# A change to a kernel

A Trainium2 kernel in Tile for eight cores. Each change is traced through the code before it is run; then its result is given, and at the end why.

## The inputs

From the reference program:

~~~python
D_MODEL = 2048
BATCH = 1
SEQ = 512
DEPTH = 1
SGU_WIDTH = D_MODEL // 2
SGU_CHUNK = 128
SGU_GROUPS = 8
SGU_GROUP_DIM = SGU_WIDTH // SGU_GROUPS
HY_WIDTH = D_MODEL // 2
HY_ORDER = 2
HY_SHORT = 3
HY_EMB = 33
HY_BANDS = (HY_EMB - 1) // 2
HY_FILTER_HIDDEN = 64
HY_DIRS = 2
HY_DECAY_TARGET = 1e-2
HY_FAST_DECAY = 0.3
HY_SLOW_DECAY = 1.5
HY_FILTER_INIT_SCALE = 0.05
N_BRANCHES = 2
D_FF = 4 * D_MODEL
IN_WIDTH = 2 * SGU_WIDTH + (HY_ORDER + 1) * HY_WIDTH + N_BRANCHES * D_MODEL
N_MOD = 6
DEEPNORM_ALPHA = (2.0 * DEPTH) ** 0.25
DEEPNORM_BETA = (8.0 * DEPTH) ** -0.25
LN_EPS = 1e-5
kernel_name = "hybrid_gmlp_hyena_deepnorm_adaln_block"
~~~

The reference program's inputs, by name, type and shape, before any split over the cores:

~~~text
x: bfloat16 [1, 512, 2048]
c: bfloat16 [1, 2048]
w_ada: bfloat16 [1, 2048, 12288]
b_ada: bfloat16 [1, 12288]
w_in: bfloat16 [1, 2048, 9216]
b_in: bfloat16 [1, 9216]
sgu_ln_g: bfloat16 [1, 1024]
sgu_ln_b: bfloat16 [1, 1024]
sgu_w: bfloat16 [1, 8, 128, 128]
sgu_b: bfloat16 [1, 8, 128]
hy_conv_w: bfloat16 [1, 3, 3072]
hy_conv_b: bfloat16 [1, 3072]
hy_w1: bfloat16 [1, 33, 64]
hy_b1: bfloat16 [1, 64]
hy_w2: bfloat16 [1, 64, 64]
hy_b2: bfloat16 [1, 64]
hy_freq: bfloat16 [1, 64]
hy_w3: bfloat16 [1, 64, 4096]
hy_skip: bfloat16 [1, 2, 1024]
w_branch_a: bfloat16 [1, 1024, 2048]
w_branch_b: bfloat16 [1, 1024, 2048]
w_o: bfloat16 [1, 2048, 2048]
b_o: bfloat16 [1, 2048]
ln1_g: bfloat16 [1, 2048]
ln1_b: bfloat16 [1, 2048]
w_m1: bfloat16 [1, 2048, 8192]
b_m1: bfloat16 [1, 8192]
w_m2: bfloat16 [1, 8192, 2048]
b_m2: bfloat16 [1, 2048]
ln2_g: bfloat16 [1, 2048]
ln2_b: bfloat16 [1, 2048]
~~~

## The kernel

This version passes the check below. Parts that the changes do not touch are left out, as marked.

~~~python
import math
import ml_dtypes
import numpy as np
import concourse.bass as bass
import concourse.tile as tile
from concourse import mybir
BF = mybir.dt.bfloat16
F32 = mybir.dt.float32
ACT = mybir.ActivationFunctionType
ALU = mybir.AluOpType
AX = mybir.AxisListType
GROUPS = [list(range(8))]
AXES = ("core_a", "core_b", "hbm")
L = 512
ALPHA = 2.0 ** 0.25
EPS = 1e-5
# ... lines 17 to 38 left out
def _split3(a):
    a = a.astype(np.float32)
    hi = a.astype(ml_dtypes.bfloat16)
    r = a - hi.astype(np.float32)
    mid = r.astype(ml_dtypes.bfloat16)
    lo = (r - mid.astype(np.float32)).astype(ml_dtypes.bfloat16)
# ... lines 45 to 47 left out
def _constants():
# ... lines 49 to 51 left out
    half = 2 * np.pi / 1024 * np.outer(t + 0.5, k + 0.5)
    full = 2 * np.pi / 1024 * np.outer(t, k + 0.5)
    dft = np.stack([_tiles(np.cos(half)), _tiles(np.sin(half))], 1).astype(bf)
    kdft = np.stack([_tiles(np.cos(full)), _tiles(-np.sin(full))], 1).astype(bf)
    tl = np.linspace(0.0, 1.0, L, dtype=np.float32)[:, None]
    omega = (2.0 * math.pi * np.arange(L, dtype=np.float32)[:, None] / L).astype(np.float32)
    bands = np.linspace(1e-4, 15, 16, dtype=np.float32)[None, :]
    feats = np.concatenate([tl, np.cos(bands * omega), -np.sin(bands * omega)], -1).astype(np.float32)
    feats = np.stack([p.T for p in _split3(feats)], 1)
    lo, hi = math.log(1e-2) / 1.5, math.log(1e-2) / 0.3
    deltas = np.abs(np.linspace(lo, hi, 1024, dtype=np.float32))
    win = (np.exp(-tl * deltas) / 512.0).astype(bf)
    eye = np.eye(128, dtype=np.float32)
# ... lines 65 to 76 stand in the diff
        def acc(name):
            return pp.tile([128, 512], F32, name=name, tag="acc", bufs=3)
        def ch(name):
            return pp.tile([128, 512], F32, name=name, tag="ch", bufs=3)
        turn = [0]
        def any_acc(name):
            turn[0] += 1
            return (acc, ch)[turn[0] % 2](name)
        def sm(name, shape=(128, 512), dt=F32):
            return pp.tile(list(shape), dt, name=name, tag="sm", bufs=2)
        def block(outs_, n, name):
# ... lines 88 to 93 stand in the diff
                send(cc, 0, dst, src, cc.shared_outs[0], pat)
        crow = T([2, 128], BF, "crow")
        s.dma_start(out=crow[:], in_=I["c"][0, :].rearrange("(a b) -> a b", b=128))
        xt = T([128, 4, 256], BF, "xt", tag="z0")
        s.dma_start(out=xt[:], in_=I["x"][0].rearrange("(n p) d -> p n d", p=128))
        badar = T([96, 128], BF, "badar")
        s.dma_start(out=badar[:], in_=I["b_ada"][0, :].rearrange("(a b) -> a b", b=128))
        eye = T([128, 128], BF, "eye")
        dma(out=eye[:], in_=K["eye"][:, :])
        wada1 = T([128, 2, 4096], BF, "wada1", tag="RD")
# ... lines 104 to 119 stand in the diff
        win = wina[:, 0:16 * 640].rearrange("p (k g c) -> p k g c", k=16, c=128)
        wgt = wina[:, 16 * 640:16 * 1152].rearrange("p (g k c) -> p g k c", g=2, c=256)
        wiv = I["w_in"][0]
        w5 = wiv[:, 0:5120].rearrange("d (g c) -> d g c", c=1024)
        w4 = wiv[:, 5120:9216].rearrange("(k p) (g c) -> p g k c", p=128, c=2048)
        KS = [2 * r + j for j in range(2) for r in range(8)]
        def load_win(k):
            dma(out=win[:, k], in_=w5[k * 128:(k + 1) * 128, :, bass.ds(pid * 128, 128)])
        for k in KS[:5]:
            load_win(k)
        w3 = T([64, 4, 128], BF, "w3", tag="a1")
        dma(out=w3[:], in_=I["hy_w3"][0].rearrange("h (g c) -> h g c", c=1024)[:, :, bass.ds(pid * 128, 128)])
        wind = T([128, 4, 128], BF, "wind", tag="a2")
        dma(out=wind[:], in_=K["win"][:, :].rearrange("(n p) c -> p n c", p=128)[:, :, bass.ds(pid * 128, 128)])
        skr = T([1, 2, 128], BF, "skr")
        dma(out=skr[:], in_=I["hy_skip"][:, :, :])
        ct = T([128, 16384], BF, "ct")
        xall = ct[:, 0:8192].rearrange("p (r j f) -> p r j f", r=8, j=2)
        wo = ct[:, 8192:12288].rearrange("p (k c) -> p k c", c=256)
        gt = ct[:, 12288:14336].rearrange("p (n a c) -> p n a c", n=4, c=128)
# ... lines 140 to 142 left out
        dft = et[:, 4096:8192].rearrange("p (i n f) -> p i n f", i=2, n=4)
# ... lines 144 to 146 left out
        xto = T([128, 2, 512], BF, "xto")
        for j in range(2):
            p = sm(f"pxt{j}", (128, 512), BF)
            for n in range(4):
                pe.transpose(p[:, n * 128:(n + 1) * 128], xt[:, n, j * 128:(j + 1) * 128], eye[:])
            v.tensor_copy(xto[:, j, :], p[:])
        pc = sm("pc", (128, 2), BF)
        pe.transpose(pc[:, 0:2], crow[:], eye[0:2, 0:2])
# ... lines 155 to 164 stand in the diff
            v.tensor_copy(part[:], pm[:, 0:n])
            return part
# ... lines 167 to 177 stand in the diff
            send(cc, 0, mala[:], mpa[:], so[0], "R p f -> S p R f")
            for j in range(2):
                send(cc, 1 + j, xall[:, :, j, :], xto[:, j, :], xall[:, :, j, :], "R p f -> S p R f")
# ... lines 181 to 201 stand in the diff
        small.append(lambda: dma(out=lbrb[:], in_=I["sgu_ln_b"][:, :]))
        sbrb = T([1, 128], BF, "sbrb")
        small.append(lambda: dma(out=sbrb[:], in_=I["sgu_b"][0]))
        for k in KS[5:]:
            load_win(k)
            if small:
                small.pop(0)()
        dma(out=kdft, in_=K["kdft"][:, :, :, :])
        dma(out=dft, in_=K["dft"][:, :, :, :])
        for g in range(2):
            for q in range(2):
                dma(out=wgt[:, g, 8 * q:8 * q + 8, :], in_=w4[:, g, 8 * q:8 * q + 8, bass.ds(pid * 256, 256)])
                if small:
                    small.pop(0)()
        while small:
            small.pop(0)()
        lrow = T([32, 128], BF, "lrow")
        dma(out=lrow[0:16, :], in_=I["ln1_g"][0, :].rearrange("(a b) -> a b", b=128))
# ... lines 220 to 242 stand in the diff
            return y
# ... lines 244 to 383 stand in the diff
        vm2 = T([128, 4], F32, "vm2")
        v.tensor_tensor(vm2[:], vs[:, 0:4], vs[:, 0:4], ALU.mult)
        v.tensor_tensor(vm2[:], vs[:, 4:8], vm2[:], ALU.subtract)
        vr = T([128, 4], F32, "vr")
        v.tensor_scalar(vm2[:], vm2[:], EPS, None, ALU.add)
        s.activation(vm2[:], vm2[:], ACT.Sqrt)
        v.reciprocal(vr[:], vm2[:])
# ... lines 391 to 441 stand in the diff
                p = acc(f"pa{h}{j}")
# ... lines 443 to 449 stand in the diff
                for j in range(2):
                    mix = T([128, 256], BF, f"mix{h}{j}", tag=f"b{2 * h + j}")
                    p = ch(f"pbh{h}{j}")
                    for k in range(8):
                        pe.matmul(p[:, 0:256], wbb[:, k, j * 128:(j + 1) * 128], yall[1][:, k, hs], start=(k == 0), stop=(k == 7))
                    tb = T([128, 256], F32, f"tb{j}", tag=("a2", "a4")[j])
                    v.tensor_tensor(tb[:], p[:, 0:256], gates[1][j][:, hs], ALU.mult)
                    v.tensor_tensor(mix[:], tb[:], ta[:, j, hs], ALU.add)
# ... lines 458 to 488 stand in the diff
                st = T([1, 2, 512], BF, f"st{h}")
# ... lines 490 to 501 stand in the diff
        rstd = T([128, 512], F32, "rstd", tag="z1")
        std = T([128, 512], F32, "std", tag="z2")
        var = T([128, 512], F32, "var", tag="q0")
        gb = T([128, 8, 2], F32, "gb")
# ... lines 506 to 570 stand in the diff
            for n in range(4):
                p = any_acc(f"pm2{n}")
                fo = fall[n // 2][:, :, :, (n % 2) * 128:(n % 2) * 128 + 128]
# ... lines 574 to 579 stand in the diff
                v.scalar_tensor_tensor(r2[:], p[:, 0:256], rst2[:, n:n + 1], g2b[:], ALU.mult, ALU.mult)
                v.tensor_tensor(r2[:], r2[:], base[:, n, :], ALU.add)
                v.tensor_reduce(s2[:, 0:1], r2[:], AX.X, ALU.add)
                s.activation(r2s[:], r2[:], ACT.Square, accum_out=s2[:, 1:2])
                send(cc, n, sall[:, n], s2[:], sall[:, n], "R p f -> S p R f")
                m2 = T([128, 4], F32, f"m2_{n % 2}")
                v.tensor_reduce(m2[:, 0:2], sall[:, n].rearrange("p r f -> p f r"), AX.X, ALU.add)
                v.tensor_scalar(m2[:, 0:2], m2[:, 0:2], 1.0 / 2048.0, None, ALU.mult)
                v.tensor_tensor(m2[:, 2:3], m2[:, 0:1], m2[:, 0:1], ALU.mult)
                v.tensor_tensor(m2[:, 2:3], m2[:, 1:2], m2[:, 2:3], ALU.subtract)
                v.tensor_scalar(m2[:, 2:3], m2[:, 2:3], EPS, None, ALU.add)
                s.activation(m2[:, 2:3], m2[:, 2:3], ACT.Sqrt)
                v.reciprocal(m2[:, 3:4], m2[:, 2:3])
                v.scalar_tensor_tensor(r2[:], r2[:], m2[:, 0:1], l2r[:, 0, :], ALU.subtract, ALU.mult)
                yo = T([128, 256], BF, f"yo{n % 2}", tag=f"b{2 + n % 2}")
                v.scalar_tensor_tensor(yo[:], r2[:], m2[:, 3:4], l2r[:, 1, :], ALU.mult, ALU.add)
                send(cc, 4 + n, oall[:, n], yo[:], oall[:, n], "R p f -> S p R f")
                dma(out=out[0][n * 128:(n + 1) * 128, :], in_=oall[:, n].rearrange("p r c -> p (r c)"))
~~~

## The check

Each version is built for the chip and then run in the instruction-level simulator with its race detector on. The run must end, and the outputs must be finite and agree with the reference within bounds. A version can fail by a data race, a semaphore race, a deadlock, NaN or inf, wrong values, a read of memory that it has not written, or a refusal by the build. The simulator fills memory that was never written with NaN and refuses most reads of bytes that still belong to an earlier tile. Tile gives a tile its slot at its first write; tiles of one tag take their slots in the order in which the code first writes them, while other ready work may be reordered; a deadlock over slots is found when the kernel is built. The race detector takes semaphore waits and drains, with what follows from them, as order. Queue order serves between TensorE's matmuls and transposes, except in the row-tile case below; on another engine it does not order a compute instruction's write after an earlier compute instruction's read, whatever the distance. It also counts as data races, when nothing orders them, two engines on one PSUM bank and 32-partition quadrant, reads included; two matmuls from different row tiles of one tiling mode into one bank and quadrant; and two Pool instructions in which different Q7 cores both read or both write the same 16 partitions, the cores being counted from each operand's start partition. A wait on an engine's compute instruction covers its earlier compute instructions. Most reads of SBUF or PSUM bytes last written under another tensor's name are refused, padding included.

## Change 1, to the kernel above

~~~diff
--- before.py
+++ after.py
@@ -65,12 +65,23 @@
     return dict(dft=dft, kdft=kdft, feats=np.ascontiguousarray(feats), win=win, eye=eye.astype(bf))
 def kernel(tc, ins, outs):
     nc = tc.nc
-    v, s, pe = nc.vector, nc.scalar, nc.tensor
+    class Ordered:
+        def __init__(self, eng, names):
+            self.eng, self.names = eng, names
+        def __getattr__(self, n):
+            f = getattr(self.eng, n)
+            if n not in self.names:
+                return f
+            return lambda *a, **k: tc.keep_in_program_order(f(*a, **k))
+    v = Ordered(nc.vector, ("tensor_copy", "tensor_tensor", "tensor_scalar", "scalar_tensor_tensor", "tensor_reduce",
+                            "reciprocal", "memset"))
+    s = Ordered(nc.scalar, ("activation", "copy", "dma_start"))
+    pe = Ordered(nc.tensor, ("matmul", "transpose"))
     K = {n: nc.inline_tensor(a, name="const_" + n) for n, a in _constants().items()}
     I = {n: a for n, a in ins.items()}
     out = outs[0]
     pid = nc.sync.partition_id()
-    dma = nc.sync.dma_start
+    dma = Ordered(nc.sync, ("dma_start",)).dma_start
     with tc.sbuf_pool(name="sb", bufs=1) as sb, tc.psum_pool(name="ps", bufs=1) as pp:
         def T(shape, dt=F32, name=None, tag=None):
             return sb.tile(list(shape), dt, name=name, tag=tag or name)
@@ -88,6 +99,7 @@
             return tc.collective(replica_groups=GROUPS, shared_outs=outs_, sems=n, stream=name)
         def send(cc, i, dst, src, sync, pat):
             inc = cc.remote_dma_broadcast_einops(dst, src, remote_sem=cc.sems[i], repeat=pat)
+            tc.keep_in_program_order(cc.last_trigger)
             cc.wait_inc(cc.sems[i], inc, acquire=[sync])
         def xchg(dst, src, pat, name):
             with block([dst], 1, name) as cc:
@@ -104,16 +116,16 @@
         wav = I["w_ada"][0].rearrange("(j p) c -> p j c", p=128)
         for i in range(4):
             dma(out=wada1[:, :, i * 1024:(i + 1) * 1024], in_=wav[:, :, i * 1024:(i + 1) * 1024])
-        NB = 40
-        rows = T([NB, 128], BF, "rows")
+        rowsa = T([21, 128], BF, "rowsa")
+        rowsb = T([15, 128], BF, "rowsb")
+        rowsf = T([3, 64], BF, "rowsf")
         bv = I["b_in"][0, :]
         feats = T([33, 3, 512], BF, "feats", tag="SZ")
         dma(out=feats[:], in_=K["feats"][:, :, :])
         w1 = T([33, 64], BF, "w1")
         dma(out=w1[:], in_=I["hy_w1"][0])
-        v.memset(rows[:], 0.0)
-        for j, n in ((37, "hy_b1"), (38, "hy_b2"), (39, "hy_freq")):
-            dma(out=rows[j:j + 1, 0:64], in_=I[n][:, :])
+        for j, n in enumerate(("hy_b1", "hy_b2", "hy_freq")):
+            dma(out=rowsf[j:j + 1, :], in_=I[n][:, :])
         w2r = T([64, 64], BF, "w2r")
         dma(out=w2r[:], in_=I["hy_w2"][0])
         wina = T([128, 16 * 1152], BF, "wina", tag="RB")
@@ -155,10 +167,12 @@
         csil = T([128, 2], BF, "csil")
         s.activation(csil[:], pc[:, 0:2], ACT.Silu)
         mods = T([128, 96], F32, "mods")
-        def modpart(lo, hi, wsl, nm):
+        def modpart(lo, hi, wsl, nm, mid=(-1, None)):
             n = hi - lo
             pm = sm("pm" + nm)
             for q in range(n):
+                if q == mid[0]:
+                    mid[1]()
                 for j in range(2):
                     pe.matmul(pm[:, q:q + 1], wsl(j, q), csil[:, j:j + 1], start=(j == 0), stop=(j == 1))
             part = T([128, n], F32, "mpart" + nm)
@@ -167,11 +181,12 @@
         def modsum(al, lo, hi):
             v.tensor_reduce(mods[:, lo:hi], al.rearrange("p r f -> p f r"), AX.X, ALU.add)
             v.tensor_tensor(mods[:, lo:hi], mods[:, lo:hi], badc[:, lo:hi], ALU.add)
-        mpa = modpart(0, 32, lambda j, q: wada1[:, j, q * 128:(q + 1) * 128], "a")
         pb = sm("pb", (128, 96), BF)
-        pe.transpose(pb[:], badar[:], eye[0:96, 0:96])
         badc = T([128, 96], F32, "badc")
-        v.tensor_copy(badc[:], pb[:])
+        def bias():
+            pe.transpose(pb[:], badar[:], eye[0:96, 0:96])
+            v.tensor_copy(badc[:], pb[:])
+        mpa = modpart(0, 32, lambda j, q: wada1[:, j, q * 128:(q + 1) * 128], "a", (24, bias))
         mala = T([128, 8, 32], F32, "mala", tag="mal")
         with block([mala[:], xall], 3, "in") as cc:
             so = cc.shared_outs
@@ -181,21 +196,21 @@
         v.tensor_copy(win[0:1, 10:16:2, 0, 0:1], mpa[0:1, 0:3].unsqueeze(2))
         v.tensor_copy(win[0:1, 1:16:2, 0, 0:1], mpa[0:1, 0:8].unsqueeze(2))
         small = []
-        small.append(lambda: dma(out=rows[0:5, :], in_=bv[0:5120].rearrange("(g c) -> g c", c=1024)[:, bass.ds(pid * 128, 128)]))
+        small.append(lambda: dma(out=rowsa[0:5, :], in_=bv[0:5120].rearrange("(g c) -> g c", c=1024)[:, bass.ds(pid * 128, 128)]))
         for t in range(3):
-            small.append(lambda t=t: dma(out=rows[9 + 3 * t:12 + 3 * t, :],
+            small.append(lambda t=t: dma(out=rowsa[9 + 3 * t:12 + 3 * t, :],
                          in_=I["hy_conv_w"][0, t, :].rearrange("(g c) -> g c", c=1024)[:, bass.ds(pid * 128, 128)]))
-        small.append(lambda: dma(out=rows[18:21, :], in_=I["hy_conv_b"][0, :].rearrange("(g c) -> g c", c=1024)[:, bass.ds(pid * 128, 128)]))
+        small.append(lambda: dma(out=rowsa[18:21, :], in_=I["hy_conv_b"][0, :].rearrange("(g c) -> g c", c=1024)[:, bass.ds(pid * 128, 128)]))
         vbr = T([1, 128], BF, "vbr")
         small.append(lambda: dma(out=vbr[:], in_=bv[1024:2048][bass.ds(pid * 128, 128)].unsqueeze(0)))
         for g in range(2):
-            small.append(lambda g=g: dma(out=rows[5 + 2 * g:7 + 2 * g, :],
+            small.append(lambda g=g: dma(out=rowsa[5 + 2 * g:7 + 2 * g, :],
                          in_=bv[5120 + 2048 * g:7168 + 2048 * g][bass.ds(pid * 256, 256)].rearrange("(a b) -> a b", b=128)))
-        small.append(lambda: dma(out=rows[21:22, :], in_=I["sgu_ln_g"][:, :]))
-        small.append(lambda: dma(out=rows[22:24, :], in_=I["b_o"][0, :].rearrange("(a b) -> a b", b=128)))
+        small.append(lambda: dma(out=rowsb[0:1, :], in_=I["sgu_ln_g"][:, :]))
+        small.append(lambda: dma(out=rowsb[1:3, :], in_=I["b_o"][0, :].rearrange("(a b) -> a b", b=128)))
         for j, n in ((24, "ln1_g"), (26, "ln1_b")):
-            small.append(lambda j=j, n=n: dma(out=rows[j:j + 2, :], in_=I[n][0, bass.ds(pid * 256, 256)].rearrange("(a b) -> a b", b=128)))
-        small.append(lambda: dma(out=rows[28:36, :], in_=I["b_m1"][0, :].rearrange("(a b) -> a b", b=128)))
+            small.append(lambda j=j, n=n: dma(out=rowsb[j - 21:j - 19, :], in_=I[n][0, bass.ds(pid * 256, 256)].rearrange("(a b) -> a b", b=128)))
+        small.append(lambda: dma(out=rowsb[7:15, :], in_=I["b_m1"][0, :].rearrange("(a b) -> a b", b=128)))
         sgw = T([128, 128], BF, "sgw")
         small.append(lambda: dma(out=sgw[:], in_=I["sgu_w"][0, 0]))
         lbrb = T([1, 128], BF, "lbrb")
@@ -220,23 +235,25 @@
         dma(out=lrow[16:32, :], in_=I["ln1_b"][0, :].rearrange("(a b) -> a b", b=128))
         dma(out=wba, in_=I["w_branch_a"][0].rearrange("(k p) c -> p k c", p=128))
         dma(out=wbb, in_=I["w_branch_b"][0].rearrange("(k p) c -> p k c", p=128))
-        wada2 = T([128, 2, 8192], BF, "wada2", tag="RA")
-        for i in range(4):
-            dma(out=wada2[:, :, i * 2048:(i + 1) * 2048], in_=wav[:, :, 4096 + i * 2048:6144 + i * 2048])
-        dma(out=wo, in_=I["w_o"][0].rearrange("(k p) c -> p k c", p=128))
+        rt = T([128, 16384], BF, "rt")
+        wada2 = rt[:].rearrange("p (b j c) -> p b j c", b=4, j=2)
+        wm1 = rt[:].rearrange("p (b k c) -> p b k c", b=4, k=16)
         l2r = T([128, 3, 256], BF, "l2r")
-        for j, n in enumerate(("ln2_g", "ln2_b", "b_m2")):
-            dma(out=l2r[:, j, :], in_=I[n][:, :].to_broadcast([128, 256]))
-        pr0 = sm("pr0", (128, NB), BF)
-        pe.transpose(pr0[:, 0:8], rows[32:40, :], eye[32:40, 32:40])
-        col0 = T([128, 8], F32, "col0")
-        v.tensor_copy(col0[:], pr0[:, 0:8])
+        def load_late():
+            for i in range(4):
+                dma(out=wada2[:, i], in_=wav[:, :, 4096 + i * 2048:6144 + i * 2048])
+            for j, n in enumerate(("ln2_g", "ln2_b", "b_m2")):
+                dma(out=l2r[:, j, :], in_=I[n][:, :].to_broadcast([128, 256]))
+        pr0 = sm("pr0", (128, 4), BF)
+        pe.transpose(pr0[0:64, 0:3], rowsf[:], eye[0:3, 0:3])
+        col0 = T([64, 3], F32, "col0")
+        v.tensor_copy(col0[:], pr0[0:64, 0:3])
+        fb = T([64, 3], F32, "fb")
+        v.tensor_scalar(fb[:, 2:3], col0[:, 2:3], 1.0 / (2 * math.pi), None, ALU.mult)
+        v.tensor_scalar(fb[:, 0:2], col0[:, 0:2], fb[:, 2:3], None, ALU.mult)
         def sin_layer(p_in, b, nm):
-            y = T([64, 512], F32, "sy" + nm, tag="q" + str(int(nm) - 1))
-            fb = T([64, 2], F32, "sfb" + nm)
-            v.tensor_scalar(fb[:, 0:1], col0[0:64, 7:8], 1.0 / (2 * math.pi), None, ALU.mult)
-            v.tensor_tensor(fb[:, 1:2], fb[:, 0:1], col0[0:64, b:b + 1], ALU.mult)
-            v.tensor_scalar(y[:], p_in, fb[:, 0:1], fb[:, 1:2], ALU.mult, ALU.add)
+            y = T([64, 512], F32, "sy" + nm, tag=f"q{b}")
+            v.tensor_scalar(y[:], p_in, fb[:, 2:3], fb[:, b:b + 1], ALU.mult, ALU.add)
             n = T([64, 512], F32, "sn" + nm, tag="q2")
             v.tensor_scalar(n[:], y[:], MAGIC, MAGIC, ALU.add, ALU.subtract)
             v.tensor_tensor(y[:], y[:], n[:], ALU.subtract)
@@ -244,140 +261,181 @@
         p1 = sm("p1")
         for i in range(3):
             pe.matmul(p1[0:64, :], w1[:], feats[:, i, :], start=(i == 0), stop=(i == 2))
-        y1 = sin_layer(p1[0:64, :], 5, "1")
+        y1 = sin_layer(p1[0:64, :], 0, "1")
         h1 = T([64, 512], F32, "h1", tag="q4")
         s.activation(h1[:], y1[:], ACT.Sin, scale=6.283185)
         w2 = T([64, 64], F32, "w2")
         v.tensor_copy(w2[:], w2r[:])
-        p2 = sm("p2")
-        pe.matmul(p2[0:64, :], w2[:], h1[:], start=True, stop=True)
-        y2 = sin_layer(p2[0:64, :], 6, "2")
-        h2f = T([64, 512], BF, "h2f", tag="a4")
-        s.activation(h2f[:], y2[:], ACT.Sin, scale=6.283185)
-        w3p = T([64, 2, 2, 128], BF, "w3p", tag="a3")
-        v.tensor_tensor(w3p[:, 0], w3[:, 0:2], w3[:, 2:4], ALU.add)
-        v.tensor_tensor(w3p[:, 1], w3[:, 0:2], w3[:, 2:4], ALU.subtract)
         modsum(mala[:], 0, 32)
         sc1p = T([128, 16], F32, "sc1p")
         v.tensor_scalar(sc1p[:], mods[:, 16:32], 1.0, None, ALU.add)
         xf = xall.rearrange("p r j f -> p (r j) f")
-        for k in KS:
+        def modulate(i):
+            k = KS[i]
             v.tensor_scalar(xf[:, k, :], xf[:, k, :], sc1p[:, k:k + 1], mods[:, k:k + 1], ALU.mult, ALU.add)
-        for n in range(4):
-            p = sm(f"pg{n}")
-            pe.matmul(p[:], h2f[:, n * 128:(n + 1) * 128], w3p[:].rearrange("h a b c -> h (a b c)"), start=True, stop=True)
-            v.tensor_tensor(gt[:, n], p[:].rearrange("p (a c) -> p a c", c=128),
-                            wind[:, n, :].unsqueeze(1).to_broadcast([128, 4, 128]), ALU.mult)
-        v.scalar_tensor_tensor(gt[0:1, 0, 0:2, :], skr[:], 1.0 / 512.0, gt[0:1, 0, 0:2, :], ALU.mult, ALU.add)
         ones = T([128, 128], BF, "ones")
         v.memset(ones[:], 1.0)
+        onesf = T([1, 128], F32, "onesf")
+        v.memset(onesf[:], 1.0)
         pacc = {g: (ch if g > 1 else acc)(f"pin{g}") for g in range(5)}
-        for i, k in enumerate(KS):
+        def inproj(i):
+            k = KS[i]
             for g in (2, 3, 4, 0):
                 pe.matmul(pacc[g][:], win[:, k, g, :], xf[:, k, :], start=(i == 0), stop=(i == 15))
             for n in range(4):
                 pe.matmul(pacc[1][:, n * 128:(n + 1) * 128], xf[:, k, n * 128:(n + 1) * 128], win[:, k, 1, :],
                           start=(i == 0 and n == 0), stop=False, skip_group_check=True)
+        for i in range(3):
+            modulate(i)
+        p2 = sm("p2")
+        pe.matmul(p2[0:64, :], w2[:], h1[:], start=True, stop=True)
+        y2 = sin_layer(p2[0:64, :], 1, "2")
+        h2f = T([64, 512], BF, "h2f", tag="a4")
+        s.activation(h2f[:], y2[:], ACT.Sin, scale=6.283185)
+        for i in range(3, 8):
+            modulate(i)
+        w3p = T([64, 2, 2, 128], BF, "w3p", tag="a3")
+        for i in range(6):
+            inproj(i)
+        v.tensor_tensor(w3p[:, 0], w3[:, 0:2], w3[:, 2:4], ALU.add)
+        v.tensor_tensor(w3p[:, 1], w3[:, 0:2], w3[:, 2:4], ALU.subtract)
+        def filt(n):
+            p = sm(f"pg{n}")
+            pe.matmul(p[:], h2f[:, n * 128:(n + 1) * 128], w3p[:].rearrange("h a b c -> h (a b c)"), start=True, stop=True)
+            v.tensor_tensor(gt[:, n], p[:].rearrange("p (a c) -> p a c", c=128),
+                            wind[:, n, :].unsqueeze(1).to_broadcast([128, 4, 128]), ALU.mult)
+            if n == 0:
+                v.scalar_tensor_tensor(gt[0:1, 0, 0:2, :], skr[:], 1.0 / 512.0, gt[0:1, 0, 0:2, :], ALU.mult, ALU.add)
+        for i in range(6, 16):
+            if i >= 8:
+                modulate(i)
+            inproj(i)
+            if i in (8, 9, 10, 11):
+                filt(i - 8)
+            if i == 13:
+                cola = T([128, 21], F32, "cola")
+                pra = sm("pra", (128, 21), BF)
+                pe.transpose(pra[:], rowsa[:], eye[0:21, 0:21])
+                v.tensor_copy(cola[:], pra[:])
         for n in range(4):
             pe.matmul(pacc[1][:, n * 128:(n + 1) * 128], ones[0:1, :], vbr[:], start=False, stop=(n == 3), skip_group_check=True)
-        prow = sm("prow", (128, NB), BF)
-        pe.transpose(prow[:, 0:36], rows[0:36, :], eye[0:36, 0:36])
-        col = T([128, 36], F32, "col")
-        v.tensor_copy(col[:], prow[:, 0:36])
-        for kt in range(4):
+        zc = T([128, 3, 512], BF, "zc", tag="SZ")
+        zps = [T([128, 514], F32, f"zp{g}", tag=f"z{g}") for g in range(3)]
+        c0s = [T([128, 512], F32, f"cv{g}", tag=f"q{g}") for g in range(3)]
+        for g in range(3):
+            v.memset(zps[g][:, 0:1], 0.0)
+            v.memset(zps[g][:, 513:514], 0.0)
+        def conv_a(g):
+            s.activation(zps[g][:, 1:513], pacc[2 + g][:], ACT.Identity, bias=cola[:, 2 + g:3 + g])
+            s.activation(c0s[g][:], zps[g][:, 0:512], ACT.Identity, bias=cola[:, 18 + g:19 + g], scale=cola[:, 9 + g:10 + g])
+        def conv_v(g):
+            zp, c0 = zps[g], c0s[g]
+            v.scalar_tensor_tensor(c0[:], zp[:, 1:513], cola[:, 12 + g:13 + g], c0[:], ALU.mult, ALU.add)
+            v.scalar_tensor_tensor(zc[:, g, :], zp[:, 2:514], cola[:, 15 + g:16 + g], c0[:], ALU.mult, ALU.add)
+        def spectrum(kt):
             p = sm(f"psp{kt}")
             for ri in range(2):
                 for n in range(4):
                     pe.matmul(p[:, ri * 256:(ri + 1) * 256], kdft[:, ri, n, kt * 128:(kt + 1) * 128],
                               gt[:, n, 2 * ri:2 * ri + 2, :].rearrange("p a c -> p (a c)"), start=(n == 0), stop=(n == 3))
             s.copy(spec[:, kt].rearrange("p a b c -> p (a b c)"), p[:])
-        zc = T([128, 3, 512], BF, "zc", tag="SZ")
-        for g in range(3):
-            zp = T([128, 514], F32, f"zp{g}", tag=f"z{g}")
-            v.memset(zp[:, 0:1], 0.0)
-            v.memset(zp[:, 513:514], 0.0)
-            s.activation(zp[:, 1:513], pacc[2 + g][:], ACT.Identity, bias=col[:, 2 + g:3 + g])
-            c0 = T([128, 512], F32, f"cv{g}", tag=f"q{g}")
-            s.activation(c0[:], zp[:, 0:512], ACT.Identity, bias=col[:, 18 + g:19 + g], scale=col[:, 9 + g:10 + g])
-            v.scalar_tensor_tensor(c0[:], zp[:, 1:513], col[:, 12 + g:13 + g], c0[:], ALU.mult, ALU.add)
-            v.scalar_tensor_tensor(zc[:, g, :], zp[:, 2:514], col[:, 15 + g:16 + g], c0[:], ALU.mult, ALU.add)
         ut = T([128, 4, 128], BF, "ut0", tag="b0")
         x1t = T([128, 4, 128], BF, "x1t", tag="b1")
-        for src, dst in ((0, ut), (1, x1t)):
+        def tok_major(src, dst):
             p = sm(f"pzt{src}", (128, 512), BF)
             for n in range(4):
                 pe.transpose(p[:, n * 128:(n + 1) * 128], zc[:, src, n * 128:(n + 1) * 128], eye[:])
             v.tensor_copy(dst[:].rearrange("p n c -> p (n c)"), p[:])
+        conv_a(0)
+        conv_v(0)
+        conv_a(1)
+        spectrum(0)
+        spectrum(1)
+        tok_major(0, ut)
+        conv_v(1)
+        conv_a(2)
+        spectrum(2)
+        spectrum(3)
         uT = T([128, 512], BF, "uT", tag="a0")
         vg = T([128, 4, 128], F32, "vg", tag="q5")
         vst = T([128, 8], F32, "vst")
         vsq = T([128, 128], F32, "vsq")
         for n in range(4):
             s.activation(vg[:, n, :], pacc[1][:, n * 128:(n + 1) * 128], ACT.Gelu, accum_out=vst[:, n:n + 1])
-        s.activation(uT[:], pacc[0][:], ACT.Gelu, bias=col[:, 0:1])
+        s.activation(uT[:], pacc[0][:], ACT.Gelu, bias=cola[:, 0:1])
         for n in range(4):
             s.activation(vsq[:], vg[:, n, :], ACT.Square, accum_out=vst[:, 4 + n:5 + n])
         vsa = T([128, 8, 8], F32, "vsa")
         xchg(vsa[:], vst[:], "R p f -> S p R f", "vs")
-        yb = T([128, 512], BF, "yb", tag="b4")
-        for o in range(2):
+        yfs = [T([128, 4, 128], BF, f"yf{i}", tag=("b3", "a1")[i]) for i in range(2)]
+        def forward(o, u):
             pf = [ch(f"pf{o}{i}") for i in range(2)]
             for i in range(2):
                 for kt in range(4):
                     for n in range(4):
-                        pe.matmul(pf[i][:, kt * 128:(kt + 1) * 128], dft[:, i, n, kt * 128:(kt + 1) * 128], ut[:, n, :],
+                        pe.matmul(pf[i][:, kt * 128:(kt + 1) * 128], dft[:, i, n, kt * 128:(kt + 1) * 128], u[:, n, :],
                                   start=(n == 0), stop=(n == 3))
+            return pf
+        def product(o, pf):
             uc = pf[0][:].rearrange("p (k c) -> p k c", c=128)
             us = pf[1][:].rearrange("p (k c) -> p k c", c=128)
             kr = spec[:, :, 0, o, :]
             ki = spec[:, :, 1, o, :]
             tmp = [T([128, 4, 128], F32, f"ct{i}", tag=f"q{i}") for i in range(4)]
-            yf = [T([128, 4, 128], BF, f"yf{i}", tag=("b3", "a1")[i]) for i in range(2)]
             v.tensor_tensor(tmp[0][:], uc, kr, ALU.mult)
             v.tensor_tensor(tmp[3][:], uc, ki, ALU.mult)
             v.tensor_tensor(tmp[1][:], us, ki, ALU.mult)
-            v.tensor_tensor(yf[0][:], tmp[0][:], tmp[1][:], ALU.add)
+            v.tensor_tensor(yfs[0][:], tmp[0][:], tmp[1][:], ALU.add)
             v.tensor_tensor(tmp[2][:], us, kr, ALU.mult)
-            v.tensor_tensor(yf[1][:], tmp[2][:], tmp[3][:], ALU.subtract)
-            pi = ch(f"pi{o}")
-            if o == 0:
-                for n in range(4):
-                    for i in range(2):
-                        for kt in range(4):
-                            pe.matmul(pi[:, n * 128:(n + 1) * 128], dft[:, i, kt, n * 128:(n + 1) * 128], yf[i][:, kt, :],
-                                      start=(i == 0 and kt == 0), stop=(i == 1 and kt == 3))
-                ut = T([128, 4, 128], BF, "ut1", tag="b2")
-                v.tensor_tensor(ut[:].rearrange("p n c -> p (n c)"), pi[:], x1t[:].rearrange("p n c -> p (n c)"), ALU.mult)
-            else:
-                for i in range(2):
-                    for kt in range(4):
-                        pe.matmul(pi[:], yf[i][:, kt, :], dft[:, i, kt, :], start=(i == 0 and kt == 0), stop=(i == 1 and kt == 3))
-                v.tensor_tensor(yb[:], pi[:], zc[:, 2, :], ALU.mult)
+            v.tensor_tensor(yfs[1][:], tmp[2][:], tmp[3][:], ALU.subtract)
+        gates = [[T([128, 512], BF, f"gate{g}{j}") for j in range(2)] for g in range(2)]
+        pgt = {}
+        def gate(g, j, k0, k1):
+            if k0 == 0:
+                pgt[g, j] = acc(f"pgt{g}{j}")
+            p = pgt[g, j]
+            for k in range(k0, k1):
+                pe.matmul(p[:], wgt[:, g, k, j * 128:(j + 1) * 128], xf[:, k, :], start=(k == 0), stop=(k == 15))
+            if k1 == 16:
+                s.activation(gates[g][j][:], p[:], ACT.Sigmoid, bias=cola[:, 5 + 2 * g + j:6 + 2 * g + j])
+        pf = forward(0, ut)
+        tok_major(1, x1t)
+        product(0, pf)
+        conv_v(2)
+        v.tensor_copy(wada2[0:1, 0, 0, 0:1], vst[0:1, 0:1])
+        load_late()
+        gate(0, 0, 0, 16)
+        pi = ch("pi0")
+        for n in range(4):
+            for i in range(2):
+                for kt in range(4):
+                    pe.matmul(pi[:, n * 128:(n + 1) * 128], dft[:, i, kt, n * 128:(n + 1) * 128], yfs[i][:, kt, :],
+                              start=(i == 0 and kt == 0), stop=(i == 1 and kt == 3))
+        ut1 = T([128, 4, 128], BF, "ut1", tag="b2")
+        v.tensor_tensor(ut1[:].rearrange("p n c -> p (n c)"), pi[:], x1t[:].rearrange("p n c -> p (n c)"), ALU.mult)
+        prw = sm("prw", (128, 16), BF)
+        pe.transpose(prw[:, 0:15], rowsb[:], eye[0:15, 0:15])
+        colb = T([128, 15], F32, "colb")
+        v.tensor_copy(colb[:], prw[:, 0:15])
         pwt = sm("pwt", (128, 128), BF)
         pe.transpose(pwt[:], sgw[:], eye[:])
         wsT = T([128, 128], BF, "wsT")
         v.tensor_copy(wsT[:], pwt[:])
+        gate(0, 1, 0, 8)
+        pf = forward(1, ut1)
+        product(1, pf)
         prs = sm("prs")
         pe.matmul(prs[0:1, 0:128], ones[:, 0:1], wsT[:], start=True, stop=True)
         rsr = T([1, 128], F32, "rsr", tag="vsq")
         v.tensor_copy(rsr[:], prs[0:1, 0:128])
         lbr = T([1, 128], F32, "lbr")
         v.tensor_copy(lbr[:], lbrb[:])
-        onesf = T([1, 128], F32, "onesf")
-        v.memset(onesf[:], 1.0)
+        gate(0, 1, 8, 16)
         prb = sm("prb")
         pe.matmul(prb[:, 0:128], lbr[:], rsr[:], start=True, stop=False)
         pe.matmul(prb[:, 0:128], ones[0:1, :], sbrb[:], start=False, stop=True)
         rb = T([128, 128], F32, "rb")
         v.tensor_copy(rb[:], prb[:, 0:128])
-        gates = [[T([128, 512], BF, f"gate{g}{j}") for j in range(2)] for g in range(2)]
-        def gate(g, j):
-            p = acc(f"pgt{g}{j}")
-            for k in range(16):
-                pe.matmul(p[:], wgt[:, g, k, j * 128:(j + 1) * 128], xf[:, k, :], start=(k == 0), stop=(k == 15))
-            s.activation(gates[g][j][:], p[:], ACT.Sigmoid, bias=col[:, 5 + 2 * g + j:6 + 2 * g + j])
-        gate(0, 0)
-        gate(0, 1)
         vs = T([128, 8], F32, "vs")
         v.tensor_reduce(vs[:], vsa[:].rearrange("p r f -> p f r"), AX.X, ALU.add)
         v.tensor_scalar(vs[:], vs[:], 1.0 / 1024.0, None, ALU.mult)
@@ -391,51 +449,42 @@
         vn = T([128, 4, 128], BF, "vn", tag="a2")
         for n in range(4):
             v.tensor_scalar(vn[:, n, :], vg[:, n, :], vs[:, n:n + 1], vr[:, n:n + 1], ALU.subtract, ALU.mult)
+        gate(1, 0, 0, 8)
+        pi = ch("pi1")
+        for i in range(2):
+            for kt in range(4):
+                pe.matmul(pi[:], yfs[i][:, kt, :], dft[:, i, kt, :], start=(i == 0 and kt == 0), stop=(i == 1 and kt == 3))
         pmx = sm("pmx")
         for n in range(4):
             pe.matmul(pmx[:, n * 128:(n + 1) * 128], vn[:, n, :], wsT[:], start=True, stop=True)
         mx = T([128, 4, 128], F32, "mx", tag="q4")
-        v.scalar_tensor_tensor(mx[:], pmx[:].rearrange("p (n q) -> p n q", q=128), col[:, 21:22],
+        v.scalar_tensor_tensor(mx[:], pmx[:].rearrange("p (n q) -> p n q", q=128), colb[:, 0:1],
                                rb[:].unsqueeze(1).to_broadcast([128, 4, 128]), ALU.mult, ALU.add)
         ya = T([128, 512], BF, "ya", tag="a3")
         v.tensor_tensor(ya[:], mx[:].rearrange("p n q -> p (n q)"), uT[:], ALU.mult)
         xchg(yall[0], ya[:], "R p f -> S p R f", "ya")
-        gate(1, 0)
-        gate(1, 1)
+        yb = T([128, 512], BF, "yb", tag="b4")
+        v.tensor_tensor(yb[:], pi[:], zc[:, 2, :], ALU.mult)
         xchg(yall[1], yb[:], "R p f -> S p R f", "yb")
-        mpb = modpart(32, 80, lambda j, q: wada2[:, j, q * 128:(q + 1) * 128], "b")
+        v.tensor_copy(wo[0:1, 0, 0:1], yb[0:1, 0:1])
+        dma(out=wo, in_=I["w_o"][0].rearrange("(k p) c -> p k c", p=128))
+        gate(1, 0, 8, 16)
+        gate(1, 1, 0, 16)
+        mpb = modpart(32, 80, lambda j, q: wada2[:, q // 16, j, q % 16 * 128:(q % 16 + 1) * 128], "b")
         malb = T([128, 8, 48], F32, "malb", tag="mal")
         xchg(malb[:], mpb[:], "R p f -> S p R f", "mb")
-        modsum(malb[:], 32, 80)
-        pidv = nc.vector.partition_id()
-        own = T([128, 4, 2], F32, "own")
-        for i in range(3):
-            v.tensor_copy(own[:, i, :], mods[:, bass.ds(pidv * 2 + (32 + 16 * i), 2)])
-        plr = sm("plr", (128, 32), BF)
-        pe.transpose(plr[:], lrow[:], eye[0:32, 0:32])
-        lng = T([128, 32], F32, "lng")
-        v.tensor_copy(lng[:], plr[:])
-        gall = T([128, 16], F32, "gall")
-        v.scalar_tensor_tensor(gall[:], mods[:, 64:80], 1.0, lng[:, 0:16], ALU.add, ALU.mult)
-        ball = T([128, 16], F32, "ball")
-        v.scalar_tensor_tensor(ball[:], mods[:, 64:80], 1.0, lng[:, 16:32], ALU.add, ALU.mult)
-        v.tensor_tensor(ball[:], ball[:], mods[:, 48:64], ALU.add)
-        gown = T([128, 2], F32, "gown")
-        v.scalar_tensor_tensor(gown[:], own[:, 2, :], 1.0, col[:, 24:26], ALU.add, ALU.mult)
-        gbo = T([128, 2], F32, "gbo")
-        v.tensor_tensor(gbo[:], own[:, 0, :], col[:, 22:24], ALU.mult)
         mixall = ct[:, 0:8192].rearrange("p (h r j f) -> p h r j f", h=2, r=8, j=2)
         qall = T([128, 2, 8, 2, 258], BF, "qall", tag="RD")
         stall = T([8, 2, 2, 512], BF, "stall", tag="SZ")
         malg = T([128, 8, 16], F32, "malg")
         ta = T([128, 2, 512], F32, "ta", tag="RJ")
-        wm1 = T([128, 16, 1024], BF, "wm1", tag="RA")
         m1v = I["w_m1"][0].rearrange("(k p) c -> p k c", p=128)
         m2v = I["w_m2"][0].rearrange("(r f p) c -> p f r c", r=8, f=8)
         wm2 = et[:].rearrange("p (f r c) -> p f r c", f=8, r=8)
         def load_wm1(c):
             for q in range(2):
-                dma(out=wm1[:, 8 * q:8 * q + 8, c * 256:(c + 1) * 256], in_=m1v[:, 8 * q:8 * q + 8, c * 256:(c + 1) * 256])
+                dma(out=wm1[:, c, 8 * q:8 * q + 8, :], in_=m1v[:, 8 * q:8 * q + 8, c * 256:(c + 1) * 256])
+        load_wm1(0)
         def bra(h):
             hs = slice(h * 256, (h + 1) * 256)
             for j in range(2):
@@ -443,7 +492,17 @@
                 for k in range(8):
                     pe.matmul(p[:, 0:256], wba[:, k, j * 128:(j + 1) * 128], yall[0][:, k, hs], start=(k == 0), stop=(k == 7))
                 v.tensor_tensor(ta[:, j, hs], p[:, 0:256], gates[0][j][:, hs], ALU.mult)
+        plr = sm("plr", (128, 32), BF)
+        pe.transpose(plr[:], lrow[:], eye[0:32, 0:32])
+        lng = T([128, 32], F32, "lng")
+        v.tensor_copy(lng[:], plr[:])
         bra(0)
+        pidv = nc.vector.partition_id()
+        own = T([128, 4, 2], F32, "own")
+        gall = T([128, 16], F32, "gall")
+        ball = T([128, 16], F32, "ball")
+        gown = T([128, 2], F32, "gown")
+        gbo = T([128, 2], F32, "gbo")
         with block([mixall, qall[:], stall[:], malg[:]], 11, "mid") as cc:
             for h in range(2):
                 hs = slice(h * 256, (h + 1) * 256)
@@ -458,31 +517,42 @@
                     send(cc, 2 * h + j, mixall[:, h, :, j, :], mix[:], mixall[:, h, :, j, :], "R p f -> S p R f")
                 if h == 0:
                     bra(1)
-            mpg = modpart(80, 96, lambda j, q: wada2[:, j, (48 + q) * 128:(49 + q) * 128], "g")
+            mpg = modpart(80, 96, lambda j, q: wada2[:, 3, j, q * 128:(q + 1) * 128], "g")
             send(cc, 10, malg[:], mpg[:], malg[:], "R p f -> S p R f")
-            load_wm1(0)
+            modsum(malb[:], 32, 80)
+            for i in range(3):
+                v.tensor_copy(own[:, i, :], mods[:, bass.ds(pidv * 2 + (32 + 16 * i), 2)])
+            v.tensor_tensor(gbo[:], own[:, 0, :], colb[:, 1:3], ALU.mult)
+            v.scalar_tensor_tensor(gown[:], own[:, 2, :], 1.0, colb[:, 3:5], ALU.add, ALU.mult)
+            v.scalar_tensor_tensor(gall[:], mods[:, 64:80], 1.0, lng[:, 0:16], ALU.add, ALU.mult)
+            v.scalar_tensor_tensor(ball[:], mods[:, 64:80], 1.0, lng[:, 16:32], ALU.add, ALU.mult)
+            v.tensor_tensor(ball[:], ball[:], mods[:, 48:64], ALU.add)
+            qf = qall[:, 0].rearrange("p r j f -> p (r j) f")
+            v.tensor_copy(qf[:, :, 256], gall[:])
+            v.tensor_copy(qf[:, :, 257], ball[:])
             r1 = T([128, 2, 512], F32, "r1", tag="RJ")
             rbf = T([128, 2, 512], BF, "rbf", tag="q4")
             rsq = T([128, 2, 512], BF, "rsq", tag="q5")
-            for h in range(2):
+            def project(h, j):
+                hs = slice(h * 256, (h + 1) * 256)
+                q = T([128, 256], BF, f"qs{h}{j}", tag=("b4", "a3", "b2", "b3")[2 * h + j])
+                p = any_acc(f"po{h}{j}")
+                for i, k in enumerate(KS):
+                    pe.matmul(p[:, 0:256], wo[:, k, j * 128:(j + 1) * 128], mixall[:, h, k // 2, k % 2, :], start=(i == 0), stop=(i == 15))
+                t = T([128, 256], F32, f"tr{j}", tag=("a2", "a4")[j])
+                s.activation(t[:], p[:, 0:256], ACT.Identity, bias=gbo[:, j:j + 1], scale=own[:, 0, j:j + 1])
+                v.scalar_tensor_tensor(r1[:, j, hs], xto[:, j, hs], ALPHA, t[:], ALU.mult, ALU.add)
+                s.activation(q[:], r1[:, j, hs], ACT.Copy, scale=gown[:, j:j + 1])
+                v.tensor_copy(rbf[:, j, hs], r1[:, j, hs])
+                s.activation(rsq[:, j, hs], r1[:, j, hs], ACT.Square)
+                send(cc, 4 + 2 * h + j, qall[:, h, :, j, 0:256], q[:], qall[:, h, :, j, :], "R p f -> S p R f")
+                if (h, j) != (1, 1):
+                    c = 1 + 2 * h + j
+                    v.tensor_copy(wm1[0:1, c, 0:16:8, 0:1], q[0:1, 0:2].unsqueeze(2))
+                    load_wm1(c)
+            def sums(h):
                 hs = slice(h * 256, (h + 1) * 256)
                 pst = sm(f"pst{h}")
-                for j in range(2):
-                    q = T([128, 256], BF, f"qs{h}{j}", tag=("b4", "a3", "b2", "b3")[2 * h + j])
-                    p = any_acc(f"po{h}{j}")
-                    for i, k in enumerate(KS):
-                        pe.matmul(p[:, 0:256], wo[:, k, j * 128:(j + 1) * 128], mixall[:, h, k // 2, k % 2, :], start=(i == 0), stop=(i == 15))
-                    t = T([128, 256], F32, f"tr{j}", tag=("a2", "a4")[j])
-                    s.activation(t[:], p[:, 0:256], ACT.Identity, bias=gbo[:, j:j + 1], scale=own[:, 0, j:j + 1])
-                    v.scalar_tensor_tensor(r1[:, j, hs], xto[:, j, hs], ALPHA, t[:], ALU.mult, ALU.add)
-                    s.activation(q[:], r1[:, j, hs], ACT.Copy, scale=gown[:, j:j + 1])
-                    v.tensor_copy(rbf[:, j, hs], r1[:, j, hs])
-                    s.activation(rsq[:, j, hs], r1[:, j, hs], ACT.Square)
-                    send(cc, 4 + 2 * h + j, qall[:, h, :, j, 0:256], q[:], qall[:, h, :, j, :], "R p f -> S p R f")
-                    if (h, j) != (1, 1):
-                        c = 1 + 2 * h + j
-                        v.tensor_copy(wm1[0:1, 0:16:8, c * 256:c * 256 + 1], q[0:1, 0:2].unsqueeze(2))
-                        load_wm1(c)
                 for i, t in ((0, rbf), (1, rsq)):
                     for j in range(2):
                         pe.matmul(pst[0:1, i * 256:(i + 1) * 256], ones[:, 0:1], t[:, j, hs], start=(j == 0), stop=(j == 1))
@@ -490,12 +560,20 @@
                 v.tensor_copy(st[:, 0, :], pst[0:1, :])
                 v.tensor_tensor(st[:, 1, :], pst[0:1, :], st[:, 0, :], ALU.subtract)
                 send(cc, 8 + h, stall[:, h], st[:], stall[:, h], "R p a f -> S (R p) a f")
-                if h == 0:
-                    qf = qall[:, 0].rearrange("p r j f -> p (r j) f")
-                    v.tensor_copy(qf[:, :, 256], gall[:])
-                    v.tensor_copy(qf[:, :, 257], ball[:])
-        for f in range(8):
-            dma(out=wm2[:, f], in_=m2v[:, f])
+            project(0, 0)
+            project(0, 1)
+            project(1, 0)
+            sums(0)
+            project(1, 1)
+            def up(h, f):
+                n = 258 if h == 0 else 256
+                p = any_acc(f"pm1{h}{f}")
+                for i, k in enumerate(KS):
+                    pe.matmul(p[:, 0:n], wm1[:, f // 2, k, f % 2 * 128:f % 2 * 128 + 128], qall[:, h, k // 2, k % 2, 0:n],
+                              start=(i == 0), stop=(i == 15))
+                return p
+            pm = {(0, 0): up(0, 0)}
+            sums(1)
         modsum(malg[:], 80, 96)
         v.tensor_copy(own[:, 3, :], mods[:, bass.ds(pidv * 2 + 80, 2)])
         mub = T([128, 512], F32, "mub", tag="z0")
@@ -506,65 +584,76 @@
         rst2 = T([128, 4], F32, "rst2")
         fall0 = T([128, 8, 8, 256], BF, "fall0", tag="RB")
         fall = [fall0[:], ct[:].rearrange("p (f r c) -> p f r c", f=8, r=8)]
+        ftb = T([128, 4, 256], BF, "ftb", tag="q1")
+        def stats(h):
+            hs = slice(h * 256, (h + 1) * 256)
+            ps = sm(f"pstb{h}")
+            for i in range(2):
+                pe.matmul(ps[:], ones[0:8, :], stall[:, h, i, :], start=(i == 0), stop=(i == 1))
+            v.tensor_scalar(mub[:, hs], ps[:, 0:256], 1.0 / 2048.0, None, ALU.mult)
+            v.tensor_tensor(var[:, hs], mub[:, hs], mub[:, hs], ALU.mult)
+            v.scalar_tensor_tensor(var[:, hs], ps[:, 256:512], 1.0 / 2048.0, var[:, hs], ALU.mult, ALU.subtract)
+            v.tensor_scalar(var[:, hs], var[:, hs], EPS, None, ALU.add)
+            s.activation(std[:, hs], var[:, hs], ACT.Sqrt)
+        def tok_scale(h):
+            hs = slice(h * 256, (h + 1) * 256)
+            pr2 = sm(f"pr2{h}")
+            for n in range(2):
+                pe.matmul(pr2[:, n:n + 1], rstd[0:1, h * 256 + n * 128:h * 256 + (n + 1) * 128], onesf[0:1, 0:1], start=True, stop=True)
+            v.tensor_copy(rst2[:, 2 * h:2 * h + 2], pr2[:, 0:2])
+            v.tensor_tensor(rst2[:, 2 * h:2 * h + 2], rst2[:, 2 * h:2 * h + 2], rst2[:, 2 * h:2 * h + 2], ALU.mult)
+        dg = T([128, 2, 128], F32, "dg", tag="q3")
+        dgh = T([128, 2, 2, 128], BF, "dgh", tag="a0")
+        g2b = T([128, 256], F32, "g2b", tag="gate00")
+        gbm2 = T([128, 256], F32, "gbm2", tag="gate01")
+        x1 = T([128, 2, 512], BF, "x1", tag="q2")
+        lg = T([128, 2, 2], F32, "lg")
+        def g2_rows():
+            for j in range(2):
+                v.tensor_scalar(dg[:, j, :], eye[:], own[:, 3, j:j + 1], None, ALU.mult)
+            v.tensor_copy(dgh[:, 0], dg[:])
+            v.tensor_tensor(dgh[:, 1], dg[:], dgh[:, 0], ALU.subtract)
+            pg2 = sm("pg2")
+            for i in range(2):
+                pe.matmul(pg2[:, 0:256], ones[:], dgh[:, i].rearrange("p j c -> p (j c)"), start=(i == 0), stop=(i == 1))
+            v.tensor_copy(g2b[:], pg2[:, 0:256])
+            v.tensor_tensor(gbm2[:], g2b[:], l2r[:, 2, :], ALU.mult)
+            v.tensor_scalar(lg[:, 0, :], colb[:, 3:5], ALPHA, None, ALU.mult)
+            v.tensor_scalar(lg[:, 1, :], colb[:, 5:7], ALPHA, None, ALU.mult)
+        def residual(h, j):
+            hs = slice(h * 256, (h + 1) * 256)
+            v.tensor_tensor(r1[:, j, hs], r1[:, j, hs], mub[:, hs], ALU.subtract)
+            v.tensor_tensor(r1[:, j, hs], r1[:, j, hs], rstd[:, hs], ALU.mult)
+            v.tensor_scalar(x1[:, j, hs], r1[:, j, hs], lg[:, 0, j:j + 1], lg[:, 1, j:j + 1], ALU.mult, ALU.add)
         with block(fall, 16, "ffn") as cc:
             for h in range(2):
                 hs = slice(h * 256, (h + 1) * 256)
-                n = 258 if h == 0 else 256
                 for f in range(8):
-                    p = any_acc(f"pm1{h}{f}")
-                    for i, k in enumerate(KS):
-                        pe.matmul(p[:, 0:n], wm1[:, k, f * 128:(f + 1) * 128], qall[:, h, k // 2, k % 2, 0:n], start=(i == 0), stop=(i == 15))
+                    p = pm[h, f] if (h, f) in pm else up(h, f)
                     if f == 0:
-                        ps = sm(f"pstb{h}")
-                        for i in range(2):
-                            pe.matmul(ps[:], ones[0:8, :], stall[:, h, i, :], start=(i == 0), stop=(i == 1))
-                        v.tensor_scalar(mub[:, hs], ps[:, 0:256], 1.0 / 2048.0, None, ALU.mult)
-                        v.tensor_tensor(var[:, hs], mub[:, hs], mub[:, hs], ALU.mult)
-                        v.scalar_tensor_tensor(var[:, hs], ps[:, 256:512], 1.0 / 2048.0, var[:, hs], ALU.mult, ALU.subtract)
-                        v.tensor_scalar(var[:, hs], var[:, hs], EPS, None, ALU.add)
-                        s.activation(std[:, hs], var[:, hs], ACT.Sqrt)
+                        pm[h, 1] = up(h, 1)
+                        stats(h)
                     if h == 0:
                         v.tensor_scalar(gb[:, f, 0:1], p[:, 256:257], -1.0, None, ALU.mult)
-                        v.tensor_tensor(gb[:, f, 1:2], p[:, 257:258], col[:, 28 + f:29 + f], ALU.add)
+                        v.tensor_tensor(gb[:, f, 1:2], p[:, 257:258], colb[:, 7 + f:8 + f], ALU.add)
                     a = T([128, 256], F32, f"fa{f % 2}", tag=("a2", "a4")[f % 2])
                     v.scalar_tensor_tensor(a[:], mub[:, hs], gb[:, f, 0:1], p[:, 0:256], ALU.mult, ALU.add)
                     v.scalar_tensor_tensor(a[:], std[:, hs], gb[:, f, 1:2], a[:], ALU.mult, ALU.add)
-                    ft = T([128, 256], BF, f"ft{f % 4}", tag=("b4", "a3", "b0", "b1")[f % 4])
-                    v.scalar_tensor_tensor(ft[:], a[:], 0.0, a[:], ALU.max, ALU.mult)
-                    send(cc, 8 * h + f, fall[h][:, f], ft[:], fall[h][:, f], "R p f -> S p R f")
-                v.reciprocal(rstd[:, hs], std[:, hs])
-                pr2 = sm(f"pr2{h}")
-                for n in range(2):
-                    pe.matmul(pr2[:, n:n + 1], rstd[0:1, h * 256 + n * 128:h * 256 + (n + 1) * 128], onesf[0:1, 0:1], start=True, stop=True)
-                v.tensor_copy(rst2[:, 2 * h:2 * h + 2], pr2[:, 0:2])
-                v.tensor_tensor(rst2[:, 2 * h:2 * h + 2], rst2[:, 2 * h:2 * h + 2], rst2[:, 2 * h:2 * h + 2], ALU.mult)
-        dg = T([128, 2, 128], F32, "dg", tag="q3")
-        dgh = T([128, 2, 2, 128], BF, "dgh", tag="q1")
-        for j in range(2):
-            v.tensor_scalar(dg[:, j, :], eye[:], own[:, 3, j:j + 1], None, ALU.mult)
-        v.tensor_copy(dgh[:, 0], dg[:])
-        v.tensor_tensor(dgh[:, 1], dg[:], dgh[:, 0], ALU.subtract)
-        pg2 = sm("pg2")
-        for i in range(2):
-            pe.matmul(pg2[:, 0:256], ones[:], dgh[:, i].rearrange("p j c -> p (j c)"), start=(i == 0), stop=(i == 1))
-        g2b = T([128, 256], F32, "g2b", tag="gate00")
-        v.tensor_copy(g2b[:], pg2[:, 0:256])
-        gbm2 = T([128, 256], F32, "gbm2", tag="gate01")
-        v.tensor_tensor(gbm2[:], g2b[:], l2r[:, 2, :], ALU.mult)
-        lg = T([128, 2, 2], F32, "lg")
-        v.tensor_scalar(lg[:, 0, :], col[:, 24:26], ALPHA, None, ALU.mult)
-        v.tensor_scalar(lg[:, 1, :], col[:, 26:28], ALPHA, None, ALU.mult)
-        x1 = T([128, 2, 512], BF, "x1", tag="q2")
-        base = T([128, 4, 256], F32, "base", tag="RA")
-        for j in range(2):
-            v.tensor_tensor(r1[:, j, :], r1[:, j, :], mub[:], ALU.subtract)
-            v.tensor_tensor(r1[:, j, :], r1[:, j, :], rstd[:], ALU.mult)
-            v.tensor_scalar(x1[:, j, :], r1[:, j, :], lg[:, 0, j:j + 1], lg[:, 1, j:j + 1], ALU.mult, ALU.add)
-        for n in range(4):
-            p = sm(f"px1{n}", (128, 256), BF)
-            for j in range(2):
-                pe.transpose(p[:, j * 128:(j + 1) * 128], x1[:, j, n * 128:(n + 1) * 128], eye[:])
-            v.tensor_tensor(base[:, n, :], p[:], gbm2[:], ALU.add)
+                    ft = T([128, 256], BF, f"ft{f}", tag=("b4", "a3", "b0", "b1")[f])[:] if f < 4 else ftb[:, f - 4, :]
+                    v.scalar_tensor_tensor(ft, a[:], 0.0, a[:], ALU.max, ALU.mult)
+                    send(cc, 8 * h + f, fall[h][:, f], ft, fall[h][:, f], "R p f -> S p R f")
+                    if h == 0:
+                        v.tensor_copy(wm2[0:1, f, 0, 0:1], ft[0:1, 0:1])
+                        dma(out=wm2[:, f], in_=m2v[:, f])
+                    if f == 3:
+                        v.reciprocal(rstd[:, hs], std[:, hs])
+                    if f == 4:
+                        tok_scale(h)
+                        if h == 0:
+                            g2_rows()
+                    if f in (5, 6):
+                        residual(h, f - 5)
+        base = T([128, 4, 256], F32, "base", tag="RJ")
         oall = T([128, 4, 8, 256], BF, "oall", tag="RD")
         sall = T([128, 4, 8, 2], F32, "sall")
         with block([oall[:], sall[:]], 8, "out") as cc:
@@ -574,6 +663,11 @@
                 for f in range(8):
                     for r in range(8):
                         pe.matmul(p[:, 0:256], fo[:, f, r, :], wm2[:, f, r, :], start=(f == 0 and r == 0), stop=(f == 7 and r == 7))
+                    if n == 0 and f < 4:
+                        px = sm(f"px1{f}", (128, 256), BF)
+                        for j in range(2):
+                            pe.transpose(px[:, j * 128:(j + 1) * 128], x1[:, j, f * 128:(f + 1) * 128], eye[:])
+                        v.tensor_tensor(base[:, f, :], px[:], gbm2[:], ALU.add)
                 r2 = T([128, 256], F32, f"r2_{n % 2}", tag=("gate10", "a0")[n % 2])
                 s2 = T([128, 2], F32, f"s2_{n % 2}")
                 r2s = T([128, 256], F32, f"r2s{n % 2}", tag=("gate11", "a1")[n % 2])
~~~

### Trace

**Step 1, the hunks in order.**
- Wrapper: `Ordered` passes named vector, scalar, tensor and sync calls through `tc.keep_in_program_order`. `send` does the same with `cc.last_trigger`.
- Rows: `rows` [40,128] becomes `rowsa` [21,128], `rowsb` [15,128] and `rowsf` [3,64]. The memset goes.
- `modpart` gains a hook at q = 24, which writes `pb` (tag `sm`) and `badc`.
- `rt` [128,16384] carries `wada2` and `wm1` as views in place of tag `RA`. `load_late` moves those loads.
- Filter network, modulation and input projection are interleaved.
- The convolution splits into `conv_a` (ScalarE) and `conv_v` (VectorE), with `zps` on `z0`-`z2` and `c0s` on `q0`-`q2`.
- The spectral part splits into `forward` and `product`. `yfs` are shared by both orders, and gates are cut in pieces.
- The `wo` load moves behind `yb`. The modulation sums and the columns 256 and 257 of `qall` move into the `mid` block.
- The feed-forward part: `up`, `stats`, `residual`, `g2_rows`; `ftb` on `q1`, `dgh` on `a0`, `base` on `RJ`.

**Step 2, row indices.** `rowsa` gets 0:5, 5:9 (two loads of two), 9:18 and 18:21, so all 21 rows are written. `rowsb` gets 0, 1:3, 3:5 and 5:7 (j - 21 for 24 and 26), and 7:15. Old columns 21, 22:24, 24:26, 26:28 and 28+f become 0, 1:3, 3:5, 5:7 and 7+f, and each use matches. `rowsf` has three full rows of 64, so the dropped memset leaves nothing unwritten.

**Step 3, do the odd transposes spoil anything?** `pra` takes 21 bf16 columns, `pr0[0:64, 0:3]` three, `prw[:, 0:15]` fifteen. The Trainium skill's PSUM page says that a transpose of 2-byte elements writes pairs, and that an odd count zeroes the half-word after the last element. For `pr0` and `prw` that half-word lies inside the tile; for `pra` it is column 21, just past the 42 bytes of the shape but inside the bank. No read takes it: `v.tensor_copy(cola[:], pra[:])` ends at column 20. Whether a builder check objects to the odd count is not shown; a small doubt stays.

**Step 4, `pb` inside `modpart`.** The `sm` first writes run pxt0, pxt1, pc, pma, pb over two slots. pb takes pc's slot, which is free once `csil` is made, and `csil` precedes pma's first matmul. pma keeps its own bank. `badc` is bound before `modsum` is called. Closed.

**Step 5, the views of `rt`.** `wada2[:, i]` spans 2·2048 = 4096 elements and `wm1[:, c]` spans 16·256 = 4096, so block c lies on block c. Part b, q = 0, 20, 47, reads blocks 0, 1, 2 at columns 0, 512, 1920. Part g reads block 3. `load_wm1(0)` is written after part b, and c = 3 is loaded at project(1, 0), after `mpg`. The views share one tile, so the overlap is a tracked write after read.

**Step 6, program order in the filter and projection.** VectorE runs: y1, `w2`, `modsum`, `modulate(0..2)`, y2, `modulate(3..7)`, w3p, `modulate(8)`, filt 0. TensorE runs: p1, p2, inproj 0..5, 6, 7, 8, filt 0. p2 needs h1, which comes from y1, before any modulate. filt 0 needs w3p, which precedes `modulate(8)`. At i = 11, filt 3 follows inproj 11; at i = 13 `cola` is made, before `conv_a` reads it. No cycle here.

**Step 7, slots of `acc` and `ch`.** `ch` holds pin2, pin3, pin4. pf00 and pf01 need pin2 and pin3, released by `conv_a(0)` and `conv_a(1)` on ScalarE. pi0 needs pin4, released by `conv_a(2)`. All three precede `forward(0, ut)` in the code. These waits can be met.

**Step 8, slots of `q0` to `q3`.** Does each convolution tile end before the product needs its slot? The pool is `tc.sbuf_pool(name="sb", bufs=1)`, so a tag has one slot. The convolution tiles are `c0s = [T([128, 512], F32, f"cv{g}", tag=f"q{g}") for g in range(3)]`: cv0 on q0, cv1 on q1, cv2 on q2. In `product`, `tmp = [... tag=f"q{i}") for i in range(4)]` puts ct0, ct1, ct2, ct3 on q0, q1, q2, q3.

By hand:
- g = 0: `conv_a(0)` fills cv0 and `conv_v(0)` reads it, before `product(0, pf)`. ct0 gets its slot.
- g = 1: `conv_v(1)` stands after `tok_major(0, ut)`, still before the product. ct1 gets its slot.
- g = 2: `conv_a(2)` writes cv2 on ScalarE, so cv2 takes q2 once sn2 is done. The code then reads `product(0, pf)` followed by `conv_v(2)`. The last accesses of cv2 are in that later call: `v.scalar_tensor_tensor(c0[:], zp[:, 1:513], ..., c0[:], ...)` and the line writing `zc[:, 2, :]`.

Thus ct2's first write, `v.tensor_tensor(tmp[2][:], us, kr, ALU.mult)`, needs the slot that cv2 holds until `conv_v(2)` has run.

**Step 9, can `conv_v(2)` be moved ahead?** Its operands are ready early: zp2 and cv2 come from ScalarE, `cola` from VectorE. A scheduler free to reorder could put it first. But `v` is the wrapper, and both "tensor_tensor" and "scalar_tensor_tensor" are in its list. Both are held in program order on VectorE, so `conv_v(2)` must follow the ct2 write. The ct2 write waits for cv2's release, and the release waits for `conv_v(2)`. The circle is closed by one engine's order and one slot; no data, timing or core number enters. Could ct2 take its slot before cv2? First writes of a tag go in code order and cv2's is in `conv_a(2)`, earlier, so that way out is shut.

**Step 10, remaining places, briefly.** yfs are rewritten in `product(1)` after pi0 reads them, a tracked write after read. `ftb` (2 KiB on q1) follows ct1, and its second use at h = 1 is a tracked overlap. `dgh` on a0 comes after uT's read by ya. `qf[:, :, 256]` touches columns that no remote write names, since the sends go to 0:256. `base` on `RJ` follows r1's last use in `residual(1, 1)` at f = 6. None of these comes before the circle.

**Step 11, weighing.** The certain fault is the q2 circle: ct2 waits for cv2, cv2 waits for `conv_v(2)`, and `conv_v(2)` is pinned behind ct2's write. It holds on every schedule and should appear while the kernel is being built. The only rival that could come earlier is an unseen builder check on the odd transposes, which no printed line supports. The forecast is a deadlock over slots at build.

Verdict before the run: it deadlocks (chance of passing: 4 in 100).

### Result

The version deadlocked.

~~~text
concourse.bass_interp.DeadlockException: Deadlock detected!
Tile ct2_634 (needed by I-640, InstTensorTensor from kernel.py::75) is waiting for a slot of tag 'q2' of pool 'sb' (bufs=1); all of that tag's slots are held by cv2_502.
If the tiles on a line above must be live at the same time, raise bufs= for their tag or give some of them another tag.
Core 0, ins I-641, InstTensorTensor from kernel.py::75 deadlocked waiting for instruction I-640, InstTensorTensor from kernel.py::75 to complete in instruction I-641
Core 0, ins I-642, InstTensorScalarPtr from kernel.py::75 deadlocked waiting for instruction I-641, InstTensorTensor from kernel.py::75 to start in instruction I-642
Core 0, ins I-650, InstDMACopy from kernel.py::75 deadlocked waiting for instruction I-649, InstDMACopy from /o
~~~

## Trying a fix

Steps 8 and 9 found this fault: ct2_634, needed by I-640, waits for tag q2 held by cv2_502, while I-642, likely the first operation of `conv_v(2)`, waits behind I-641 and I-640. `conv_v(2)` must precede `product(0, pf)`; the message is cut after I-650.

~~~diff
--- before.py
+++ after.py
@@ -401,6 +401,6 @@
         pf = forward(0, ut)
         tok_major(1, x1t)
+        conv_v(2)
         product(0, pf)
-        conv_v(2)
         v.tensor_copy(wada2[0:1, 0, 0, 0:1], vst[0:1, 0:1])
         load_late()
~~~

With `conv_v(2)` first, its operands come from `conv_a(2)` and `cola`, both earlier in every queue, so cv2 is released before ct2's first write. No tile, tag or byte is added. The other `q`, `a`, `b`, `z`, `sm`, `acc` and `ch` slots show no similar circle. What remains is a fault hidden by the build stop: a race around the early writes to columns 256 and 257 of `qall`, or an objection to the odd transposes. Chance of passing: 77 in 100.

The patched version passed the check.

The run confirms that `conv_v(2)` before `product(0, pf)` ends the deadlock and that no other fault stops the check; the patched version was not run on a chip. The patch cures the fault: the lines that differ only put the last use of cv2 ahead of ct2's first write. "both earlier in every queue" is false: `conv_a(2)` is in ScalarE's queue and the write of `cola` in VectorE's.

## Why change 1 failed

The rule comes from the code and the message: where a tag has one slot and `Ordered` pins an engine's instructions, a use of the old tile on that engine must be written before the next tile's first write on the same engine. The original kernel kept to it by finishing both `scalar_tensor_tensor` lines of each `g` inside one loop, ahead of the products. Splitting that loop into `conv_a` and `conv_v` did no harm by itself; the fault is that `conv_v(2)` was then written after `product(0, pf)` and pinned there by the wrapper.

On a chip. The build stops while the instructions are being ordered, so no program exists and nothing reaches a chip.

The trace in hindsight. The forecast was right. Steps 8 and 9 decided it. Step 9 read the effect of `tc.keep_in_program_order` from its name, since its body is not printed; the message bears it out. One detail of step 1 is false: columns 256 and 257 of `qall` were already written inside the `mid` block before the change (under `if h == 0:`) and only move earlier within it; the verdict does not turn on it. Step 3's doubt about the odd transposes is settled for this check: the patched version keeps `pra` at 21 columns and the transposes of `rowsb` at 15 and `rowsf` at 3. The trace named no second fault, and the patched version showed none.

To carry over. When instructions of one engine are pinned to program order and a pool tag has a single slot, check that every use of the old tile on that engine stands before that engine's first write of the next tile of that tag, above all where a helper has been split and its second half moved later.
